# A change to a kernel

A Trainium2 kernel in raw Bass. Each change is traced through the code before it is run; then its result is given, and at the end why.

## The inputs

From the reference program:

~~~python
D_MODEL = 2048
BATCH = 1
SEQ = 256
DEPTH = 2
PLE_DIM = 256
EPS = 1e-6
QBLK = 128
NEG_INF = -1e30
BIG = 1e6
NSA_HEADS = 8
NSA_KV = 2
NSA_GROUP = NSA_HEADS // NSA_KV
NSA_HD = 128
CMP_STRIDE = 16
CMP_LEN = 2 * CMP_STRIDE
SEL_LEN = 64
SEL_TOPK = 16
WIN = 512
N_BRANCH = 3
DIFF_HEADS = 8
DIFF_QK = 64
DIFF_V = 2 * DIFF_QK
A_Q = NSA_HEADS * NSA_HD
A_KV = NSA_KV * NSA_HD
A_GATE = NSA_HEADS * N_BRANCH
B_QK = DIFF_HEADS * 2 * DIFF_QK
B_V = DIFF_HEADS * DIFF_V
ATTN_IN = A_Q + 6 * A_KV + A_GATE + 2 * B_QK + B_V
MIX_OUT = A_Q + B_V
LRU_W = D_MODEL
LRU_BLOCKS = 8
LRU_BW = LRU_W // LRU_BLOCKS
CONV_W = 4
LRU_C = 8.0
D_FF = -(-8 * D_MODEL // (3 * 256)) * 256
N_ATTN = (DEPTH + 1) // 2
N_REC = DEPTH // 2
kernel_name = "hybrid_nsa_diff_rglru_trunk"
~~~

The reference program's inputs, by name, type and shape:

~~~text
x: float32 [1, 256, 2048]
p: float32 [2, 1, 256, 256]
g_mix: float32 [2, 2048]
g_ffn: float32 [2, 2048]
g_ple: float32 [2, 2048]
g_final: float32 [2048]
w_in_attn: float32 [1, 2048, 5656]
cmp_pe_k: float32 [1, 32, 128]
cmp_w1_k: float32 [1, 32, 128, 128]
cmp_w2_k: float32 [1, 128, 128]
cmp_pe_v: float32 [1, 32, 128]
cmp_w1_v: float32 [1, 32, 128, 128]
cmp_w2_v: float32 [1, 128, 128]
diff_lq1: float32 [1, 64]
diff_lk1: float32 [1, 64]
diff_lq2: float32 [1, 64]
diff_lk2: float32 [1, 64]
diff_subln: float32 [1, 8, 128]
w_out_attn: float32 [1, 2048, 2048]
w_in_rec: float32 [1, 2048, 4096]
conv_w: float32 [1, 4, 2048]
conv_b: float32 [1, 2048]
lru_wa: float32 [1, 8, 256, 256]
lru_ba: float32 [1, 2048]
lru_wx: float32 [1, 8, 256, 256]
lru_bx: float32 [1, 2048]
lru_lambda: float32 [1, 2048]
w_out_rec: float32 [1, 2048, 2048]
w_ffn_gate: float32 [2, 2048, 5632]
w_ffn_up: float32 [2, 2048, 5632]
w_ffn_down: float32 [2, 5632, 2048]
w_ple_proj: float32 [2, 256, 2048]
w_ple_gate: float32 [2, 2048, 2048]
~~~

## The kernel

This version passes the check below. Parts that the changes do not touch are left out, as marked.

~~~python
from contextlib import ExitStack
import math
import numpy as np
import concourse.bass as bass
from concourse import mybir
F32 = mybir.dt.float32
F32R = mybir.dt.float32r
BF16 = mybir.dt.bfloat16
ALU = mybir.AluOpType
ACT = mybir.ActivationFunctionType
AX_X = mybir.AxisListType.X
P = 128
NT = 2
S = NT * P
D = 2048
KD = D // P
DFF = 5632
KF = DFF // P
CW = 512
# ... lines 20 to 22 left out
HEADS = 8
KVG = 4
HD = 128
NCMP = 15
CSTR = 16
DQK = 64
Q_A, KV_A, G_A = 0, 1024, 2560
Q_B, K_B, V_B = 2584, 3608, 4632
NGATE = 24
NEG = -1e30
BIGF = 3e38
LAM_INIT = 0.8 - 0.6 * math.exp(-0.3 * 0)
LRU_C = 8.0
NBLK = 8
XPAD = 260
W1_AT = [("gkvc", 1), ("kvsw", 0)]
START_BANKS = (4, 2)
FINAL = ((("v", 0, 1024), ("v", 1024, 2048)),
         (("v", 0, 512), ("a", 1280, 1664), ("v", 512, 1280), ("a", 1664, 2048)))
WARM_UP = (6, 6)
X_PARTS = (0, 256, 512, 1024, 1536, 2048)
START_ORDER = [("x", 0), ("w", 0), ("x", 1), ("w", 1)]
START_ORDER += [(kind, n) for n in range(2, 8) for kind in "wx"]
# ... lines 46 to 51 stand in the diff
        self.moved = moved
class Phase:
    def __init__(self, name, pairs, slots, kinds, src, cols, weight, first_turn=None, loop=False,
                 gain=None, dst=None, norm=None, stat=None):
        self.name, self.pairs, self.slots, self.kinds = name, pairs, slots, kinds
        self.src, self.cols, self.weight, self.loop = src, cols, weight, loop
        self.first_turn = first_turn
        self.gain, self.dst = gain, dst
        self.norm = norm
        self.stat = stat
def build_phases():
    resid = Kind("resid", "v", 2, True, moved=3)
    ph = []
    def attn(name, kinds, cols, first=False, slots=(8, 8)):
        ph.append(Phase(name, 1, slots, kinds, "B", cols, ("w_in_attn", "w_in_attn"),
                        first_turn=first, norm=0))
    qk = Kind("qk", "a", 2)
    vb = Kind("vb", "v")
    attn("qa", (qk, qk), (Q_A, Q_A + CW), first=True)
    attn("gkvc", (Kind("gates", "v", 2), Kind("kvc", "v", 2)), (G_A, KV_A), slots=(4, 8))
    attn("kvsw", (Kind("kvs", "v", 1), Kind("kvw", "v", 1)), (KV_A + CW, KV_A + 2 * CW))
    attn("qk0", (qk, qk), (Q_B, K_B))
    attn("qk1", (qk, qk), (Q_B + CW, K_B + CW))
    attn("vb", (vb, vb), (V_B, V_B + CW))
    for layer in range(2):
        if layer:
            ph.append(Phase("xb", 2, (8, 8), (Kind("xb", "v", 2),) * 2, "B", (0, CW),
                            ("w_in_rec",) * 2, first_turn=True, norm=3))
            ph.append(Phase("yb", 2, (8, 8), (Kind("yb", "a", 2),) * 2, "B", (D, D + CW),
# ... lines 81 to 84 left out
        ph.append(Phase(f"ffn{layer}", 11, (8, 8), (Kind("gate", "a"), Kind("up", "v", moved=11)), "A",
                        (0, 0), (f"w_gate{layer}", f"w_up{layer}"), first_turn=True, loop=True,
# ... lines 87 to 97 left out
    for p in ph:
        if p.name == "out0":
            turn, hi = turn + 8, hi + 8
        p.slot0, p.v0, p.turn0, p.hi0 = slot, dict(va), turn, hi
        p.per_slot = sum(p.slots)
        p.move0 = move
        p.turns, p.his = turn_no(p, p.pairs, 0) - turn, hi_no(p, p.pairs, 0) - hi
        p.per_v = {e: sum(k.evac == e for k in p.kinds) for e in "va"}
        slot += p.per_slot * p.pairs
        turn += p.turns
        hi += p.his
        move += sum(k.moved for k in p.kinds) if p.loop else p.kinds[0].moved
        for e in "va":
            va[e] += p.per_v[e] * p.pairs
    for a, b in zip([None] + ph[:-1], ph):
        b.before = a
    return ph
def slot_no(p, i, r, j):
    return i * p.per_slot + (p.slot0 + r * p.slots[0] + j)
def chunk_end(p, i, r):
    return slot_no(p, i, r, p.slots[r])
def evac_no(p, i, r):
    e = p.kinds[r].evac
    before = sum(k.evac == e for k in p.kinds[:r])
    return e, i * p.per_v[e] + (p.v0[e] + before + 1)
# ... lines 123 to 130 stand in the diff
    return p.turn0 + sum(banks_of(p, *c) for c in chunks_before(p, i, r))
def hi_no(p, i, r):
    return p.hi0 + sum(banks_of(p, *c) for c in chunks_before(p, i, r) if p.kinds[c[1]].split)
def moves_before(p, i, r):
    return i + p.move0 if p.loop else p.move0 + min(2 * i + r, p.kinds[r].moved)
def move_no(p, i, r):
    return moves_before(p, i, r) + 1
def two_before(p, i, r):
    if isinstance(i, int) and i == 0:
        return (p.before, p.before.pairs - 1, r) if p.before else None
    return (p, i - 1, r)
def slot_shape(p, r, j):
    if is_proj(p, j):
        return 0, 2, 0, CW
    if p.slots[r] == 4:
        return 4 * j, 4, 0, NGATE
    return 2 * j, 2, 0, CW
def is_last(p, i, r):
    return p.name == "ple1" and isinstance(i, int) and (i, r) == (1, 1)
def turn_slot(q, i, r):
    return 1 if q.name == "out1" and isinstance(i, int) and (i, r) == (0, 0) else 3
# ... lines 152 to 172 left out
def unit_at(t, lag):
    return AT_UNIT.index(t - lag) if t - lag in AT_UNIT else None
def trunk(nc, x, p, g_mix, g_ffn, g_ple, g_final, w_in_attn, cmp_pe_k, cmp_w1_k, cmp_w2_k,
# ... lines 176 to 181 left out
    with ctx:
# ... lines 183 to 198 left out
        stage = put("stage", [NT, CW])
# ... lines 200 to 232 left out
        qaT = at("qaT", [HEADS, S], F32, a_off)
# ... lines 234 to 259 left out
        xbT = at("xbT", [KD, XPAD], F32, s_off)
        xc = at("xc", [KD, S], F32, s_off + KD * XPAD * 4)
        yT = at("yT", [KD, S], F32, s_off + KD * XPAD * 4 + KD * S * 4)
        i_t = at("i_t", [2, 2, S], F32, s_off + KD * XPAD * 4 + 2 * KD * S * 4)
        gf = at("gf", [D], F32, s_off)
        fin = at("fin", [NT, D], F32, s_off + 8192)
        ps = ctx.enter_context(nc.psum_tensor("ps", [P, 8, CW], F32))
        TP, EX = 4, 6
        def sem(name):
            return ctx.enter_context(nc.semaphore(name))
        x_in = [sem(f"x_in{c}") for c in range(len(X_PARTS) - 1)]
        vec_in = sem("vec_in")
        p_in = sem("p_in")
        raw_in = [sem(f"raw_in{s}") for s in range(NRING)]
        hi_ready, lo_ready, w_used = sem("hi_ready"), sem("lo_ready"), sem("w_used")
        evac = {"v": sem("evac_v"), "a": sem("evac_a")}
        turned, turn_hi, turn_used = sem("turned"), sem("turn_hi"), sem("turn_used")
        tiles_turned, tiles_hi, tiles_ready = sem("tiles_turned"), sem("tiles_hi"), sem("tiles_ready")
        consts, ident_ready, gmix_in = sem("consts"), sem("ident_ready"), sem("gmix_in")
        pool_step = sem("pool_step")
        vrow_clear = sem("vrow_clear")
        sg_ready = sem("sg_ready")
        vec_turned, vec_ready = sem("vec_turned"), sem("vec_ready")
        p_turned, p_hi, p_ready = sem("p_turned"), sem("p_hi"), sem("p_ready")
        gcol_ready = sem("gcol_ready")
# ... lines 285 to 290 stand in the diff
        kz_clear = sem("kz_clear")
        scored, softmin, expd, prob_ready = sem("scored"), sem("softmin"), sem("expd"), sem("prob_ready")
        pT_made, pT_ready, pv_done, o_done = sem("pT_made"), sem("pT_ready"), sem("pv_done"), sem("o_done")
        sel_ready, z_clear, z_part, z_copied = (sem("sel_ready"), sem("z_clear"), sem("z_part"), sem("z_copied"))
        cz_ready, z_done, gelu_done, w2_done, kv_cmp = (sem("cz_ready"), sem("z_done"), sem("gelu_done"),
                                                        sem("w2_done"), sem("kv_cmp"))
        c_scored, c_shift, c_exp, c_prob = sem("c_scored"), sem("c_shift"), sem("c_exp"), sem("c_prob")
        c_T, c_Tr, c_pv, c_out = sem("c_T"), sem("c_Tr"), sem("c_pv"), sem("c_out")
        lam_dots, lam_exps = sem("lam_dots"), sem("lam_exps")
        sp_arg, sp_exp = sem("sp_arg"), sem("sp_exp")
        b_sq, b_ms, b_rms, o_ready = sem("b_sq"), sem("b_ms"), sem("b_rms"), sem("o_ready")
        conv_step = sem("conv_step")
        lru_in = [sem(f"lru_in{b}") for b in range(NBLK)]
        r_mm, r_sig, i_used = sem("r_mm"), sem("r_sig"), sem("i_used")
        r_exp, r_m, r_sqrt, r_h, r_hi, r_lo = (sem("r_exp"), sem("r_m"), sem("r_sqrt"), sem("r_h"),
                                               sem("r_hi"), sem("r_lo"))
        coef_ready, r_scan = sem("coef_ready"), sem("r_scan")
        ple_half, fin_part = sem("ple_half"), sem("fin_part")
        last_gate, last_half = sem("last_gate"), sem("last_half")
        gf_in, fin_ready, stored = sem("gf_in"), {"v": sem("fin_ready_v"), "a": sem("fin_ready_a")}, sem("stored")
        W = {"w_in_attn": w_in_attn[0], "w_out_attn": w_out_attn[0], "w_in_rec": w_in_rec[0],
             "w_out_rec": w_out_rec[0]}
# ... lines 313 to 318 left out
        W = {k: v.rearrange("(k p) n -> p k n", p=P) for k, v in W.items()}
# ... lines 320 to 322 left out
        def walk(run_chunk, after):
            prev = None
            for q in phases:
                run_chunk(q, 0, 0, prev)
                run_chunk(q, 0, 1, (q, 0, 0))
                prev = (q, q.pairs - 1, 1)
                if q.loop:
# ... lines 330 to 334 left out
            after(prev)
# ... lines 336 to 341 left out
        def tiles_of(t, c):
            return t[:, slice(4 * c, 4 * c + 4) if isinstance(c, int) else bass.ds(4 * c, 4), :]
        def column(q, i, r):
            return i if q.loop else 2 * i + r
        def finished_at(q, i, r, j, prev):
            c = None
            if j == 0 and prev and prev[0].slots[prev[2]] <= 9:
                c = two_before(q, i, r)
            elif j == 8 and q.slots[r] > 9:
                c = prev
            return c if c is not None and is_moved(*c) else None
# ... lines 353 to 359 left out
        def _(sp):
            def load_slot(q, i, r, j):
# ... lines 362 to 366 left out
                col = q.cols[r] + c0 + i * (CW if q.loop else 2 * CW)
                weight = q.weight[r].replace("gate", "proj") if is_proj(q, j) else q.weight[r]
                src = W[weight][:, k0:k0 + nk, bass.ds(col, w)]
                dst = raw[:, s, 0:nk * w].rearrange("p (k n) -> p k n", k=nk)
                sp.dma_start(dst, src).then_inc(raw_in[s], 16)
# ... lines 372 to 385 left out
            def load_x(n):
                cols = slice(X_PARTS[n], X_PARTS[n + 1])
# ... lines 388 to 394 left out
            def load_positions(kind, j):
                if kind and j == 0:
                    sp.wait_ge(vec_turned, 2)
                l = slice(4 * j, 4 * j + 4)
                sp.dma_start(w1[kind][:, l], (cmp_w1_k, cmp_w1_v)[kind][0][l].rearrange("l d e -> d l e")
                             ).then_inc(w1_in[kind], 16)
            def run_chunk(q, i, r, prev):
                for j in range(q.slots[r]):
                    if q.name == "qa" and r == 0 and j in X_AT:
                        load_x(X_AT[j])
                    load_slot(q, i, r, j)
                    if q.name == "qa" and r == 0 and j in VEC_AT:
                        load_vectors(*VEC_AT[j])
                    if q.name == "xb" and i == 0 and r == 1:
                        load_gates(q, j)
                    if (q.name, r) in W1_AT:
                        load_positions(W1_AT.index((q.name, r)), j)
                if q.name == "qa" and r == 1:
# ... lines 413 to 424 left out
            def after(prev):
# ... lines 426 to 473 left out
        def _(act):
# ... lines 475 to 483 left out
            def evacuate(q, i, r):
                kind = q.kinds[r].name
                if q.kinds[r].evac != "a" and kind != "ple":
                    return
                if not is_last(q, i, r):
                    act.wait_ge(w_used, chunk_end(q, i, r) - (kind == "ple"))
                act.wait_ge(rstd_ready, q.norm + 1)
                for m in range(NT):
                    acc = ps[:, 2 * r + m, :]
                    rs = rstd[:, q.norm, m:m + 1]
                    if kind == "gate":
                        if m == 0 and not (isinstance(i, int) and i == 0):
                            act.wait_ge(tiles_ready, move_no(q, i - 1, 1))
                        elif m == 0:
                            act.wait_ge(tiles_ready, q.move0)
                        ins = nc.scalar.activation(sg[:, m], acc, ACT.Silu, scale=rs)
                    elif kind == "ple":
                        if m == 0 and 2 * i + r > 0:
                            act.wait_ge(evac["v"], evac_no(q, i, r)[1] - 1)
                        if m == 0:
                            act.wait_ge(tiles_ready, moves_before(q, i, r))
                        ins = nc.scalar.activation(sg[:, m], acc, ACT.Sigmoid, scale=rs)
# ... lines 506 to 511 stand in the diff
            def turn_split(dst, k0, t0, gain, bank=4, banks=(0, 1)):
                for b in banks:
                    act.wait_ge(turned, t0 + (b + 1))
                    for f in range(2):
                        o = dst[0][:, k0 + 2 * b + f, :] if isinstance(k0, int) else \
                            dst[0][:, bass.ds(k0 + (2 * b + f), 1), :]
                        src = ps[:, bank + b, f * S:(f + 1) * S]
                        if gain is None:
                            ins = nc.scalar.activation(o, src, ACT.Copy)
                        else:
                            ins = nc.scalar.activation(o, src, ACT.Copy, scale=gain(k0 + 2 * b + f))
                    ins.then_inc(turn_hi, 1)
            def round_tiles(q, i, r):
                c = column(q, i, r)
                hi = X[q.dst][0]
                act.wait_ge(tiles_turned, move_no(q, i, r))
                if q.gain is None:
                    ins = nc.scalar.activation(tiles_of(hi, c), sgT, ACT.Copy)
                else:
                    for k in range(4):
                        ins = nc.scalar.activation(hi[:, 4 * c + k], sgT[:, k], ACT.Copy,
# ... lines 533 to 546 left out
            def aftermath(q, i, r):
                k = q.kinds[r]
                col = column(q, i, r)
                if k.split and banks_of(q, i, r):
                    g = (lambda kt: gain_ap(q.gain, kt)) if q.gain is not None else None
                    turn_split(X[q.dst], 4 * col, turn_no(q, i, r), g)
                if q.stat is not None:
                    done = evac["v"], evac_no(q, i, r)[1]
                    first = (ple_half, 4 * (q.name == "ple1") + col + 1) if k.name == "ple" else done
                    squares(q.stat, col, (first, done))
                    if col == 3:
                        root(q.stat)
            def run_chunk(q, i, r, prev):
                if not prev:
                    return
                in_attention = q.norm == 0 or q.name == "out0"
                for j in range(q.slots[r]):
                    if j == 7 and in_attention:
                        aftermath(*prev)
# ... lines 566 to 568 left out
                    if (c := finished_at(q, i, r, j, prev)) is not None:
                        round_tiles(*c)
                    if j == 1 and prev[0].slots[prev[2]] == 4:
                        aftermath(*two_before(q, i, r))
                    if j == turn_slot(q, i, r) + 4 and not in_attention:
                        aftermath(*prev)
                    if q.norm == 3 or q.name == "out1":
                        griffin(slot_no(q, i, r, j) - NRING - named["xb"].slot0)
                    if q.name == "qa" and j < 2:
# ... lines 578 to 582 left out
                    if q.name == "qa" and j == 2:
                        root(0)
                    if j == 3:
                        evacuate(*prev)
# ... lines 587 to 592 left out
            def after(prev):
                q, i, r = prev
                for m in range(NT):
# ... lines 596 to 599 left out
                    else:
                        act.wait_ge(last_gate, 1)
                        act.wait_ge(evac["v"], evac_no(q, i, r)[1] - 1)
                    nc.scalar.activation(sg[:, m], acc, ACT.Sigmoid, scale=rs).then_inc(sg_ready, 1)
                    nc.scalar.activation(tiny[:, 13 + m:14 + m], ident[:, 0:1], ACT.Sqrt)
                    if m:
                        act.wait_ge(evac["v"], evac_no(q, i, r)[1])
# ... lines 607 to 626 left out
            def attention(t):
# ... lines 628 to 633 left out
                if t == AT_GATES:
                    act.wait_ge(turn_used, turn_no(named["gkvc"], 0, 1))
                    nc.scalar.activation(gates_sb[:], gates_sb[:], ACT.Sigmoid).then_inc(gates_ready, 1)
                if t in AT_ZCOPY:
                    kind = AT_ZCOPY.index(t)
                    act.wait_ge(z_part, kind + 1)
                    act.wait_ge(z_clear, 1)
                    for q in range(NQ):
                        rows = slice(32 * q, 32 * q + 2 * NCMP)
                        ins = nc.scalar.activation(z_q[rows, kind], ps[rows, EX + kind, 0:HD], ACT.Copy)
                    ins.then_inc(z_copied, 1)
                if t - 1 in AT_ZSUM:
                    kind = AT_ZSUM.index(t - 1)
# ... lines 647 to 661 left out
                if (u := unit_at(t, 2)) is not None:
# ... lines 663 to 667 left out
                    else:
                        hd, m = divmod(u - 16, NT)
# ... lines 670 to 688 left out
                if t in AT_NORM:
                    g = AT_NORM.index(t)
# ... lines 691 to 693 left out
                for c in AT_OUT.get(t, ()):
                    turn_split(X["B"], 4 * c, named["out0"].turn0 - 8 + 2 * c,
                               lambda kt: gcol[:, kt:kt + 1])
            def griffin(t):
                n, off = divmod(t - AT_GATE, 4)
                if off == 0 and 0 <= n < NBLK:
# ... lines 700 to 702 left out
                    for g in range(2):
                        for e in range(2):
                            f = 2 * n + e
                            o = xbT[:, f, 0:S] if g == 0 else i_t[:, n % 2, e]
# ... lines 707 to 709 left out
                g, off = divmod(t - AT_EXP, 8)
                if off == 0 and 0 <= g < 4:
                    act.wait_ge(coef_ready, 1)
                    act.wait_ge(r_sig, 2 * g + 2)
                    for f in range(4 * g, 4 * g + 4):
                        nc.scalar.activation(decay[:, f], xbT[:, f, 0:S], ACT.Exp, scale=sp_t[:, 4, f:f + 1])
                        ins = nc.scalar.activation(th[:, f], xbT[:, f, 0:S], ACT.Tanh, scale=sp_t[:, 5, f:f + 1])
                    ins.then_inc(r_exp, 1)
                g, off = divmod(t - AT_SQRT, 8)
                if off == 0 and 0 <= g < 4:
                    act.wait_ge(r_m, g + 1)
                    nc.scalar.activation(xbT[:, 4 * g:4 * g + 4, 0:S], th[:, 4 * g:4 * g + 4], ACT.Sqrt
# ... lines 722 to 732 left out
            for kind, n in START_ORDER:
                if kind == "x":
                    c, b = divmod(n, 2)
                    turn_split(X["B"], 4 * c, 2 * c, lambda kt: gain_ap(0, kt), START_BANKS[c % 2], (b,))
                else:
                    split_slot(named["qa"], 0, 0, n)
            run(act, run_chunk, after)
        @block.vector
        def _(dve):
            steps = 0
            def step(ins):
                nonlocal steps
                steps += 1
                ins.then_inc(dve_step, 1)
                dve.wait_ge(dve_step, steps)
            def split_slot(q, i, r, j):
                t = slot_no(q, i, r, j)
                s = ring_place(t, j)
                _, nk, _, w = slot_shape(q, r, j)
                n = nk * w
                dve.wait_ge(hi_ready, t + 1)
                nc.vector.tensor_tensor(w_lo[:, s, 0:n], raw[:, s, 0:n], w_hi[:, s, 0:n].bitcast(F32),
                                        ALU.subtract).then_inc(lo_ready, 1)
            def evacuate(q, i, r):
                k = q.kinds[r]
                kind = k.name
                if k.evac != "v":
                    return
# ... lines 761 to 766 stand in the diff
                    nc.vector.tensor_copy(stage[0:NGATE, 0, 0:S], ps[0:NGATE, 2 * r, 0:S]
                                          ).then_inc(evac["v"], 1)
                    return
                if kind == "up":
                    dve.wait_ge(evac["a"], evac_no(q, i, 0)[1])
                if kind == "ple":
                    dve.wait_ge(sg_ready, 4 * (q.name == "ple1") + 2 * i + r + 1)
                for m in range(NT):
                    acc = ps[:, 2 * r + m, :]
                    rs = rstd[:, q.norm, m:m + 1] if q.norm is not None else None
                    if kind == "resid":
                        o = h[:, m, (2 * i + r) * CW:(2 * i + r + 1) * CW]
                        ins = nc.vector.tensor_tensor(o, acc, o, ALU.add)
                    elif kind == "ple":
                        c = 2 * i + r
                        nc.vector.tensor_tensor(stage[:, m], ps[:, EX + m, :], sg[:, m], ALU.mult
                                                ).then_inc(ple_step, 1)
                        dve.wait_ge(ple_step, 8 * (q.name == "ple1") + NT * c + m + 1)
                        o = h[:, m, c * CW:(c + 1) * CW]
                        ins = nc.vector.tensor_tensor(o, o, stage[:, m], ALU.add)
                        if m == 0:
                            ins.then_inc(ple_half, 1)
                    elif kind in ("kvs", "kvw"):
                        which = int(kind == "kvw")
                        nc.vector.tensor_scalar(vtok[:, which, m], acc[:, S:2 * S], rs, None, ALU.mult)
                        ins = nc.vector.tensor_scalar(stage[:, m, 0:S], acc[:, 0:S], rs, None, ALU.mult)
                    elif kind == "up":
                        ins = nc.vector.scalar_tensor_tensor(out=stage[:, m], in0=acc, scalar=rs, in1=sg[:, m],
                                                             op0=ALU.mult, op1=ALU.mult)
                    else:
                        o = {"xb": lambda: stage[:, m],
                             "kvc": lambda: stage[:, m],
                             "vb": lambda: vb_tok[:, m, r * CW:(r + 1) * CW]}[kind]()
                        ins = nc.vector.tensor_scalar(o, acc, rs, None, ALU.mult)
                ins.then_inc(evac["v"], 1)
            def turn_split(dst, k0, h0, gain, bank=4, banks=(0, 1)):
                for b in banks:
                    dve.wait_ge(turn_hi, h0 + (b + 1))
                    for f in range(2):
                        if isinstance(k0, int):
                            hi, lo = (dst[z][:, k0 + 2 * b + f, :] for z in range(2))
                        else:
                            hi, lo = (dst[z][:, bass.ds(k0 + (2 * b + f), 1), :] for z in range(2))
                        src = ps[:, bank + b, f * S:(f + 1) * S]
                        if gain is None:
                            ins = nc.vector.tensor_tensor(lo, src, hi.bitcast(F32), ALU.subtract)
                        else:
                            ins = nc.vector.scalar_tensor_tensor(
                                out=lo, in0=src, scalar=gain(k0 + 2 * b + f), in1=hi.bitcast(F32),
                                op0=ALU.mult, op1=ALU.subtract)
                    ins.then_inc(turn_used, 1)
            def turn_tiles(q, i, r, c):
                dve.wait_ge(evac["v"], evac_no(q, i, r)[1])
                col = column(q, i, r)
                rows = stage[:] if q.loop else h[:, :, col * CW:(col + 1) * CW]
                src = rows.rearrange("p m (k d) -> p k m d", k=4)[:, :, :, 32 * c:32 * c + 32]
                dst = sgT[32 * c:32 * c + 32].rearrange("p k (m t) -> p k m t", m=NT)
                for a in range(4):
# ... lines 825 to 830 stand in the diff
                dve.wait_ge(tiles_hi, move_no(q, i, r))
                if q.gain is None:
                    ins = nc.vector.tensor_tensor(tiles_of(lo, c), sgT, tiles_of(hi, c).bitcast(F32), ALU.subtract)
                else:
                    for k in range(4):
                        ins = nc.vector.scalar_tensor_tensor(
                            out=lo[:, 4 * c + k], in0=sgT[:, k], scalar=gain_ap(q.gain, 4 * c + k),
                            in1=hi[:, 4 * c + k].bitcast(F32), op0=ALU.mult, op1=ALU.subtract)
                ins.then_inc(tiles_ready, 1)
            def mean_square(stat):
                dve.wait_ge(ssq_ready, 4 * NT * (stat + 1))
                step(nc.vector.tensor_reduce(rstd[:, stat], ssq[:, stat], AX_X, ALU.add))
                nc.vector.tensor_scalar(rstd[:, stat], rstd[:, stat], 1.0 / D, EPS, ALU.mult, ALU.add
                                        ).then_inc(ms_ready, 1)
                dve.wait_ge(rms_ready, stat + 1)
                nc.vector.reciprocal(rstd[:, stat], rstd[:, stat]).then_inc(rstd_ready, 1)
                dve.wait_ge(rstd_ready, stat + 1)
            def aftermath(q, i, r):
                k = q.kinds[r]
                col = column(q, i, r)
                t0 = turn_no(q, i, r)
                banks = banks_of(q, i, r)
                if k.split and banks:
                    g = (lambda kt: gain_ap(q.gain, kt)) if q.gain is not None else None
                    turn_split(X[q.dst], 4 * col, hi_no(q, i, r), g)
                elif banks:
                    for b in range(banks):
                        dve.wait_ge(turned, t0 + b + 1)
                        if k.name == "gates":
                            nc.vector.tensor_scalar(gates_sb[:, b], ps[:, TP + (t0 + b) % 2, 0:NGATE],
                                                    rstd[:, 0, b:b + 1], None, ALU.mult).then_inc(turn_used, 1)
                            continue
                        src = ps[:, TP + (t0 + b) % 2, :].rearrange("p (f t) -> p f t", f=2)
                        c = 4 * r + 2 * b
                        g = 4 * (q.name == "qk1") + 2 * b
                        if k.name == "qk" and q.name != "qa" and r == 1:
                            for z, rows in enumerate((slice(0, DQK), slice(DQK, P))):
                                ins = nc.vector.tensor_copy(kz_pair(g)[rows, :, z, :], src[rows])
                            ins.then_inc(turn_used, 1)
                            continue
                        o = {"qa": lambda: qaT[:, c:c + 2],
                             "qk0": lambda: qbT[:, g:g + 2], "qk1": lambda: qbT[:, g:g + 2],
                             "gkvc": lambda: cmpT[:, 2 * b:2 * b + 2], "kvsw": lambda: kT[:, r],
# ... lines 874 to 885 stand in the diff
                    for f in range(4 * c, 4 * c + 4):
                        src = xbT[:, f, 3 - tap:3 - tap + S]
                        w = vecT[:, 1, 16 * (3 - tap) + f:16 * (3 - tap) + f + 1]
                        if tap == 0:
                            ins = nc.vector.tensor_scalar(xc[:, f], src, w, vecT[:, 1, 64 + f:65 + f],
                                                          ALU.mult, ALU.add)
                        else:
                            ins = nc.vector.scalar_tensor_tensor(out=xc[:, f], in0=src, scalar=w, in1=xc[:, f],
                                                                 op0=ALU.mult, op1=ALU.add)
                    ins.then_inc(conv_step, 1)
            def run_chunk(q, i, r, prev):
                if not prev:
                    return
                in_attention = q.norm == 0 or q.name == "out0"
                for j in range(q.slots[r]):
                    if j == 7 and in_attention:
                        aftermath(*prev)
                    if in_attention:
                        attention(slot_no(q, i, r, j) - NRING)
                    split_slot(q, i, r, j)
                    if j == 1 and prev[0].slots[prev[2]] == 4:
                        aftermath(*two_before(q, i, r))
                    if j == turn_slot(q, i, r) + 4 and not in_attention:
                        aftermath(*prev)
                    if q.name == "ple1" and i == 1 and r == 1 and 4 <= j < 7:
                        final_gain(j - 4)
                    if q.norm == 3 or q.name == "out1":
# ... lines 913 to 920 stand in the diff
                        split_tiles(*c)
                    if q.name == "ffn0" and isinstance(i, int) and r == 0 and j == 1:
                        dve.wait_ge(p_hi, 1)
                        for layer in range(2):
                            ins = nc.vector.tensor_tensor(
                                pT_lo[:, layer], ps[:, EX + layer, :].rearrange("p (k t) -> p k t", k=2),
                                pT_hi[:, layer].bitcast(F32), ALU.subtract)
                        ins.then_inc(p_ready, 1)
                if q.name == "xb" and i == 0 and r == 0:
                    dve.wait_ge(turned, named["xb"].turn0)
                    nc.vector.memset(xbT[:, :, 0:3], 0.0).then_inc(conv_step, 1)
                    dve.wait_ge(conv_step, 1)
            def after(prev):
                q, i, r = prev
                n, c, stat = evac_no(q, i, r)[1], 3, q.stat
                cols = slice(c * CW, (c + 1) * CW)
                for m in range(NT):
                    if m:
                        dve.wait_ge(w_used, chunk_end(q, i, r))
                    else:
                        dve.wait_ge(last_half, 1)
                    dve.wait_ge(sg_ready, 8 + m)
                    nc.vector.tensor_tensor(stage[:, m], ps[:, EX + m, :], sg[:, m], ALU.mult).then_inc(ple_step, 1)
                    dve.wait_ge(ple_step, 8 + NT * c + m + 1)
                    ins = nc.vector.tensor_tensor(h[:, m, cols], h[:, m, cols], stage[:, m], ALU.add)
                    if m:
                        ins.then_inc(evac["v"], 1)
                        dve.wait_ge(evac["v"], n)
# ... lines 949 to 965 left out
            def final_gain(c):
                cols = slice(c * CW, (c + 1) * CW)
                if c == 0:
                    dve.wait_ge(gf_in, 16)
                dve.wait_ge(evac["v"], evac_no(named["ple1"], c // 2, c % 2)[1])
# ... lines 971 to 1008 left out
            def window_halves(kind):
                dve.wait_ge(turn_used, named["kvsw"].turn0)
                for half in range(2):
                    for g in range(2):
                        src = cmpT[:, 2 * kind + g, CSTR * half:CSTR * half + NCMP * CSTR]
                        pe_l = vecT[:, 2, 32 * kind + CSTR * half:32 * kind + CSTR * (half + 1)]
                        ins = nc.vector.tensor_tensor(
                            cz[kind][:, half, g].rearrange("p (n l) -> p n l", l=CSTR),
                            src.rearrange("p (n l) -> p n l", l=CSTR),
# ... lines 1018 to 1044 left out
            def compressed_out(b):
                dve.wait_ge(c_pv, b + 1)
                for a in range(4):
                    mh = 4 * b + a
                    m, hd = divmod(mh, HEADS)
# ... lines 1050 to 1112 left out
            def attention(t):
# ... lines 1114 to 1151 left out
                if t in AT_NORM:
                    norm_heads(AT_NORM.index(t))
                for c in AT_OUT.get(t, ()):
                    turn_split(X["B"], 4 * c, named["out0"].hi0 - 8 + 2 * c, lambda kt: gcol[:, kt:kt + 1])
            def griffin(t):
                n, off = divmod(t - AT_GATE - 1, 4)
                if off == 0 and 0 <= n < NBLK:
                    dve.wait_ge(r_sig, n + 1)
                    x2 = xc[:, 2 * n:2 * n + 2]
                    nc.vector.tensor_tensor(x2, x2, i_t[:, n % 2], ALU.mult).then_inc(i_used, 1)
                g, off = divmod(t - AT_SQRT, 8)
                t4 = slice(4 * g, 4 * g + 4)
                if off == 0 and 0 <= g < 4:
                    dve.wait_ge(r_exp, g + 1)
                    step(nc.vector.tensor_tensor(xbT[:, t4, 0:S], decay[:, t4], decay[:, t4], ALU.mult))
                    nc.vector.scalar_tensor_tensor(out=th[:, t4], in0=xbT[:, t4, 0:S], scalar=1.0, in1=th[:, t4],
                                                   op0=ALU.add, op1=ALU.mult).then_inc(r_m, 1)
                g, off = divmod(t - AT_SCAN, 8)
                t4 = slice(4 * g, 4 * g + 4)
                if off == 0 and 0 <= g < 4:
                    dve.wait_ge(r_sqrt, g + 1)
                    dve.wait_ge(i_used, 2 * g + 2)
                    step(nc.vector.tensor_tensor(xc[:, t4], xbT[:, t4, 0:S], xc[:, t4], ALU.mult))
                    for f in range(4 * g, 4 * g + 4):
                        ins = nc.vector.tensor_tensor_scan(xbT[:, f, 0:S], decay[:, f], xc[:, f], 0.0,
                                                           ALU.mult, ALU.add)
                    ins.then_inc(r_scan, 1)
                if t in AT_PROD:
# ... lines 1180 to 1186 stand in the diff
                    t4 = slice(4 * g, 4 * g + 4)
                    dve.wait_ge(r_hi, g + 1)
                    nc.vector.tensor_tensor(X["B"][1][:, t4], xc[:, t4], X["B"][0][:, t4].bitcast(F32),
                                            ALU.subtract).then_inc(r_lo, 1)
            dve.wait_ge(vec_turned, 1)
            nc.vector.tensor_copy(vecT[:, 0, 0:32], ps[:, EX, 0:32]).then_inc(vec_ready, 1)
            dve.wait_ge(vec_ready, 1)
            for kind, n in START_ORDER:
                if kind == "x":
                    c, b = divmod(n, 2)
                    turn_split(X["B"], 4 * c, 2 * c, lambda kt: gain_ap(0, kt), START_BANKS[c % 2], (b,))
                else:
                    split_slot(named["qa"], 0, 0, n)
            dve.wait_ge(vec_turned, 2)
            nc.vector.tensor_copy(vecT[:].rearrange("p a b -> p (a b)")[:, 32:3 * P],
                                  ps[:, EX + 1, 32:3 * P]).then_inc(vec_ready, 1)
            dve.wait_ge(vec_ready, 2)
            dve.wait_ge(consts, 1)
            run(dve, run_chunk, after)
        @block.tensor
        def _(pe):
# ... lines 1208 to 1212 left out
            def transpose4(src, t0, tiles=4, first=None):
                if units_turned:
                    pe.wait_ge(pT_ready, units_turned)
                for f in range(tiles):
                    b = f // 2
                    if f % 2 == 0 and first is not None:
                        if t0 + b >= 4:
                            pe.wait_ge(turn_used, t0 + (b - 3))
                    elif f % 2 == 0:
                        pe.wait_ge(turn_used, t0 + (b - 1))
                    for m in range(NT):
                        bank = (t0 + b) % 2 if isinstance(t0, int) else b
                        o = ps[:, (TP + bank) if first is None else (first + b), (f % 2) * S + m * P:(f % 2) * S + (m + 1) * P]
                        ins = nc.tensor.transpose(o, src(m, f), ident[:])
                    if f % 2 == 1:
                        ins.then_inc(turned, 1)
            def multiply_slot(q, i, r, j, rows=range(NT)):
# ... lines 1230 to 1233 left out
                if j == 0:
                    pre = two_before(q, i, r)
                    if pre:
                        e, n = evac_no(*pre)
                        pe.wait_ge(evac[e], n)
                ple_p = is_proj(q, j)
                if ple_p:
                    pe.wait_ge(p_ready, 1)
                    if 2 * i + r:
                        pe.wait_ge(evac["v"], evac_no(q, i, r)[1] - 1)
                    layer = int(q.name[3])
                    xh, xl = pT_hi[:, layer], pT_lo[:, layer]
                else:
                    xh, xl = X[q.src]
                if q.first_turn and isinstance(i, int) and i == 0 and r == 0 and not ple_p:
                    if q.name == "out1":
                        pe.wait_ge(r_lo, j // 2 + 1)
                    elif q.before and (c := maker(q.before, (2 * j + 1) // 4)) and is_moved(*c):
                        pe.wait_ge(tiles_ready, move_no(*c))
                    elif q.before and q.name != "out0":
                        pe.wait_ge(turn_used, turn_no(*c) + j % 2 + 1)
                    else:
                        pe.wait_ge(turn_used, src_turn0(q) + bank_of_ktile(q, j) + 1)
                nkt = 2 if ple_p else (KF if q.src == "H" else KD)
                if q.kinds[r].name == "gates":
                    o = ps[0:NGATE, 2 * r, 0:S]
                    for k in range(k0, k0 + nk):
                        wk = slice((k - k0) * w, (k - k0 + 1) * w)
# ... lines 1262 to 1266 left out
                for m in rows:
                    o = ps[:, EX + m if ple_p else 2 * r + m, c0:c0 + w]
                    for k in range(k0, k0 + nk):
                        tok = slice(m * P, (m + 1) * P)
                        wk = slice((k - k0) * w, (k - k0 + 1) * w)
# ... lines 1272 to 1275 left out
                if NT - 1 in rows:
# ... lines 1277 to 1281 left out
            def turn(q, i, r):
                nonlocal banks_turned
                k = q.kinds[r]
                if not banks_of(q, i, r):
                    return
                e, n = evac_no(q, i, r)
                pe.wait_ge(evac[e], n)
                t0 = turn_no(q, i, r)
                banks_turned = t0 + k.banks
                if k.name == "gates":
                    for m in range(NT):
                        pe.wait_ge(turn_used, t0 + m - 1)
                        nc.tensor.transpose(ps[:, TP + (t0 + m) % 2, 0:NGATE], stage[0:NGATE, 0, m * P:(m + 1) * P],
# ... lines 1295 to 1298 left out
                else:
                    transpose4(lambda m, f: stage[:, m, f * P:(f + 1) * P], t0, tiles=2 * k.banks)
            def run_chunk(q, i, r, prev):
# ... lines 1302 to 1307 left out
                for j in () if late else range(0 if prev else 6, q.slots[r]):
                    multiply_slot(q, i, r, j)
                    if prev and j == turn_slot(q, i, r):
                        turn(*prev)
                    if q.norm == 0 or q.name == "out0":
                        attention(slot_no(q, i, r, j))
                    if q.norm == 3 or q.name == "out1":
                        griffin(slot_no(q, i, r, j) - named["xb"].slot0)
# ... lines 1316 to 1325 left out
            def after(prev):
                turn(*prev)
# ... lines 1328 to 1350 left out
            def compressed_scores(m):
                pe.wait_ge(kv_cmp, 1)
                for hd in range(HEADS):
                    mh = HEADS * m + hd
                    ins = nc.tensor.matmul(ps[:, EX + 1, 16 * mh:16 * mh + NCMP], qaT[:, hd, m * P:(m + 1) * P],
# ... lines 1356 to 1375 left out
            def score_unit(u):
# ... lines 1377 to 1380 left out
                if u in (0, 16, 24):
                    pe.wait_ge(turn_used, banks_turned)
                if u >= 16:
                    pe.wait_ge(kz_clear, 8)
                    hd, m = divmod(u - 16, NT)
# ... lines 1386 to 1390 left out
                for m, cols in enumerate(unit_parts(u)):
                    ins = nc.tensor.matmul(ps[:, EX, cols], qaT[:, u % HEADS, m * P:(m + 1) * P],
# ... lines 1393 to 1395 left out
            def turn_unit(u):
# ... lines 1397 to 1399 left out
                pe.wait_ge(turn_used, banks_turned)
# ... lines 1401 to 1406 left out
            def value_unit(v):
# ... lines 1408 to 1413 left out
                else:
# ... lines 1415 to 1417 left out
                    pe.wait_ge(evac["v"], named["vb"].v0["v"] + (v - 16) // 4 + 1)
# ... lines 1419 to 1429 left out
            def attention(t):
# ... lines 1431 to 1453 left out
                for c in AT_OUT.get(t, ()):
# ... lines 1455 to 1457 left out
                    t0 = named["out0"].turn0 - 8 + 2 * c
                    transpose4(lambda m, f: o_all[:, m, c * CW + f * P:c * CW + (f + 1) * P], t0)
                    banks_turned = t0 + 2
            def griffin(t):
                n, off = divmod(t - AT_GATE, 4)
# ... lines 1463 to 1468 left out
                else:
                    pe.wait_ge(evac["v"], named["xb"].v0["v"])
# ... lines 1471 to 1489 left out
            for j in range(6):
                multiply_slot(named["qa"], 0, 0, j)
# ... lines 1492 to 1498 left out
def unit_parts(u):
    if u < 16:
        return slice(0, P), slice(P, 3 * P)
    n = P * (u % NT + 1)
    return slice(0, n), slice(n, 2 * n)
# ... lines 1504 to 1512 left out
def src_turn0(q):
    return 0 if q.name == "qa" else q.turn0 - 8
def maker(p, c):
    return (p, c, 1) if p.loop else (p, *divmod(c, 2))
# ... lines 1517 to 1539 left out
~~~

## The check

Each version is built for the chip and then run in the instruction-level simulator with its race detector on. The run must end, and the outputs must be finite and agree with the reference within bounds. A version can fail by a data race, a semaphore race, a deadlock, NaN or inf, wrong values, a read of memory that it has not written, or a refusal by the build. The simulator fills memory that was never written with NaN and refuses most reads of bytes that still belong to an earlier tile.

## Change 1, to the kernel above

~~~diff
--- before.py
+++ after.py
@@ -46,6 +46,7 @@
 X_AT = {0: 0, 1: 1, 2: 2, 4: 3, 5: 4}
 VEC_AT = {4: (0, 2), 5: (2, 4), 6: (4, 7), 7: (7, 10)}
 PERIOD = 256
+TURNED_IN_PLACE = [("qa", 0), ("qa", 1), ("xb", 0), ("xb", 1), ("yb", 2)]
 class Kind:
     def __init__(self, name, evac, banks=0, split=False, moved=0):
         self.name, self.evac, self.banks, self.split = name, evac, banks, split
@@ -123,8 +124,14 @@
 def is_moved(p, i, r):
     k = p.kinds[r]
     return k.moved > 0 if p.loop else 2 * i + r < k.moved
+def place_no(p, i, r):
+    key = (p.name, 2 * i + r) if not p.loop else None
+    return TURNED_IN_PLACE.index(key) + 1 if key in TURNED_IN_PLACE else 0
+def places_before(p, i, r):
+    order = ("qa", "gkvc", "kvsw", "qk0", "qk1", "vb", "xb", "yb")
+    return sum((order.index(n), c) < (order.index(p.name), 2 * i + r) for n, c in TURNED_IN_PLACE)
 def banks_of(p, i, r):
-    return 0 if is_moved(p, i, r) else p.kinds[r].banks
+    return 0 if is_moved(p, i, r) or place_no(p, i, r) else p.kinds[r].banks
 def chunks_before(p, i, r):
     return [] if p.loop else [divmod(c, 2) for c in range(2 * i + r)]
 def turn_no(p, i, r):
@@ -285,6 +292,7 @@
         ssq_ready, ms_ready, rms_ready, rstd_ready = (sem("ssq_ready"), sem("ms_ready"),
                                                       sem("rms_ready"), sem("rstd_ready"))
         dve_step = sem("dve_step")
+        placed = sem("placed")
         ple_step = sem("ple_step")
         w1_in, w2_in, lam_in_sem = [sem("w1_in_k"), sem("w1_in_v")], sem("w2_in"), sem("lam_in")
         gates_ready = sem("gates_ready")
@@ -506,6 +514,8 @@
                     else:
                         if m == 0:
                             act.wait_ge(turned, turn_no(q, i, r))
+                            if places_before(q, i, r):
+                                act.wait_ge(placed, places_before(q, i, r))
                         ins = nc.scalar.activation(stage[:, m], acc, ACT.Copy if kind == "qk" else
                                                    ACT.Gelu_apprx_tanh, scale=rs)
                 ins.then_inc(sg_ready if kind == "ple" else evac["a"], 1)
@@ -761,6 +771,8 @@
                 dve.wait_ge(w_used, chunk_end(q, i, r))
                 if kind in ("gates", "kvc", "kvs", "kvw", "xb") or kind == "up" and isinstance(i, int):
                     dve.wait_ge(turned, turn_no(q, i, r))
+                if kind in ("gates", "kvc", "kvs", "kvw", "xb") and places_before(q, i, r):
+                    dve.wait_ge(placed, places_before(q, i, r))
                 if q.norm is not None and kind != "ple":
                     dve.wait_ge(rstd_ready, q.norm + 1)
                 if kind == "gates":
@@ -825,6 +837,21 @@
                     ins = nc.vector.transpose(dst[:, :, :, 32 * a:32 * a + 32], src[32 * a:32 * a + 32])
                 if c == 3:
                     ins.then_inc(tiles_turned, 1)
+            def turn_in_place(q, i, r, c):
+                dve.wait_ge(evac[q.kinds[r].evac], evac_no(q, i, r)[1])
+                col = 4 * (2 * i + r)
+                rows = slice(32 * c, 32 * c + 32)
+                src = stage[:].rearrange("p m (k d) -> p k m d", k=4)[:, :, :, 32 * c:32 * c + 32]
+                for a in range(4):
+                    o = {"qa": lambda: qaT[rows, col:col + 4, :],
+                         "xb": lambda: xbT[rows, col:col + 4, 3:3 + S],
+                         "yb": lambda: yT[rows, col:col + 4, :]}[q.name]()
+                    ins = nc.vector.transpose(
+                        o.rearrange("p k (m t) -> p k m t", m=NT)[:, :, :, 32 * a:32 * a + 32], src[32 * a:32 * a + 32])
+                if c == 3:
+                    ins.then_inc(placed, 1)
+                    if q.name == "xb":
+                        conv(2 * i + r)
             def split_tiles(q, i, r):
                 c = column(q, i, r)
                 hi, lo = X[q.dst]
@@ -874,12 +901,16 @@
                              "xb": lambda: xbT[:, 8 * i + c:8 * i + c + 2, 3:3 + S],
                              "yb": lambda: yT[:, 8 * i + c:8 * i + c + 2]}[q.name]()
                         nc.vector.tensor_copy(o, src).then_inc(turn_used, 1)
-                if k.name == "xb":
+                if k.name == "xb" and not place_no(q, i, r):
                     conv(2 * i + r)
                 if q.stat is not None and col == 3:
                     mean_square(q.stat)
             def conv(c):
-                dve.wait_ge(turn_used, named["xb"].turn0 + 2 * c + 2)
+                i, r = divmod(c, 2)
+                if place_no(named["xb"], i, r):
+                    dve.wait_ge(placed, place_no(named["xb"], i, r))
+                else:
+                    dve.wait_ge(turn_used, turn_no(named["xb"], i, r) + 2)
                 for tap in range(4):
                     if tap:
                         dve.wait_ge(conv_step, 1 + 4 * c + tap)
@@ -913,8 +944,12 @@
                         griffin(slot_no(q, i, r, j) - NRING - named["xb"].slot0)
                     if q.name == "qa" and j == 2:
                         mean_square(0)
+                    if j < 4 and q.name == "gkvc" and r == 1:
+                        turn_in_place(*two_before(q, i, r), j)
                     if j == 3:
                         evacuate(*prev)
+                    if 4 <= j < 8 and place_no(*prev):
+                        turn_in_place(*prev, j - 4)
                     if 4 <= j < 8 and is_moved(*prev):
                         turn_tiles(*prev, j - 4)
                     if (c := finished_at(q, i, r, j - 1, prev)) is not None:
@@ -1180,7 +1215,10 @@
                     g = AT_PROD[t]
                     t4 = slice(4 * g, 4 * g + 4)
                     dve.wait_ge(r_scan, g + 1)
-                    dve.wait_ge(turn_used, named["yb"].turn0 + 2 * (g + 1))
+                    if place_no(named["yb"], *divmod(g, 2)):
+                        dve.wait_ge(placed, place_no(named["yb"], *divmod(g, 2)))
+                    else:
+                        dve.wait_ge(turn_used, turn_no(named["yb"], *divmod(g, 2)) + 2)
                     nc.vector.tensor_tensor(xc[:, t4], xbT[:, t4, 0:S], yT[:, t4], ALU.mult).then_inc(r_h, 1)
                 if t in AT_SPLIT:
                     g = AT_SPLIT[t]
~~~

### Trace

1. Hunks in order.
 - `TURNED_IN_PLACE` names five chunks: qa 0, qa 1, xb 0, xb 1, yb 2.
 - `place_no` and `places_before` are added. `banks_of` gives 0 for those chunks, so every `turn_no` and `turn0` after them shifts.
 - Semaphore `placed` is added.
 - The ACT write of `stage` for qk/yb waits on `placed`.
 - The DVE write of `stage` for gates/kvc/kvs/kvw/xb waits on `placed`.
 - `turn_in_place` does DVE 32x32 transposes from `stage` into `qaT`, `xbT`, `yT`.
 - `aftermath` and `conv` are re-gated, and conv 0 and 1 move into `turn_in_place`.
 - `run_chunk` calls it at j 4..7, or at j 0..3 of gkvc r=1.
 - The product waits for yT chunk g on `placed` or `turn_used`.

2. Numbering. `place_no` gives qa0=1, qa1=2, xb0=3, xb1=4, yb2=5. `places_before` gives qa0 0, qa1 1, gkvc through vb 2, xb0 2, xb1 3, xb2 and xb3 4, yb0..yb2 4, yb3 5. Could `order.index` raise for another phase? The ACT call sits in the branch for qk and yb kinds, and the DVE call is filtered to gates, kvc, kvs, kvw and xb. All those phases are in `order`. For loop phases `key` is None, which is not in the list, so a register `i` is never compared.

3. Bank counts. qa loses 4 banks, xb loses 4, yb loses 2. All are even, so the parity in `TP + (t0 + b) % 2` holds. `turn` on PE returns at `if not banks_of(q, i, r)`. ACT's `aftermath` for these kinds has no split, and DVE's has no banks. Increments and expectations shrink together. The gates transposes start two chunks' worth lower: if gkvc.turn0 is 8, m=0 waits `turn_used` 7 before reusing bank 4, last read as turn 4 of the start. That wait covers it.

4. qa by hand. In qa r=1, j=3, ACT evacuates qa0 into `stage`, having waited `w_used`. DVE at j=4..7 waits `evac["a"]` and runs c=0..3, four transposes each; the last increments `placed` to 1. ACT evacuates qa1 in gkvc r=0, j=3, after `placed` 1. gkvc r=0 has only 4 slots, so the 4..7 window never opens there. The special line `if j < 4 and q.name == "gkvc" and r == 1` uses `two_before(q, 0, 1)` = (qa, 0, 1), which is correct, and reaches `placed` 2 at j=3. The gates evacuation stands below it in the same slot and waits for 2, so it is not a self-deadlock.

5. Is the transpose geometry right? Source partitions 32a..32a+31 are tokens of half m, and columns k*128+32c.. are features. The output has partitions 32c.., column k and token m*128+32a... That is `x[token, feature]` moved to `[feature, token]`, in the same form as `turn_tiles`. The blocks are 32x32, as the Trainium skill's VectorE page on transpose paths requires. The `xbT` output has k step 260 and m step 128, three free dims, no more than the source already has. It starts 12 bytes in, a multiple of 4. The columns are qa 0..3 and 4..7, xb 0..3 and 4..7, yb2 8..11. The old indices `4*r+2*b` and `8*i+c` cover the same columns.

6. Readers of `qaT`. The printed score code waits `turn_used, banks_turned` at u=0, and `compressed_scores` waits `kv_cmp`. Neither waits on `placed`. Does that leave a race? qa1 is written at gkvc r=1, j<=3. The gates `turn_used` increments are issued by the same strict-FIFO DVE queue in the j=7 aftermath, and kT and cmpT copies follow later still. FIFO issue alone does not prove visibility to a following instruction. The order here comes from PE's wait on those `turn_used` increments, which sit on DVE compute instructions behind the transposes. The placed writes are thus complete first. Scores need kT from kvsw, so their `turn_used` target lies above gkvc's.

7. `stage` reuse after the last in-place chunks. xb1 evacuation waits `placed` 3, xb2 waits 4, and xb3 waits `turned` turn0+2, which is xb2's PE transposes. yb0 waits for xb3's `turned` count. yb1 and yb2 wait `turned` turn0+2 and +4. yb3 waits `turned` turn0+4 and `placed` 5, which DVE posts in yb(1,1), j=7. ACT evacuates yb3 in the next phase at j=3. Every write has both its PE and DVE readers behind a wait.

8. conv. xb0 is transposed in xb(0,1), j 4..7. The memset of `xbT[:, :, 0:3]` came at the end of xb(0,0) with `conv_step` 1. At c=3 conv(0) waits `placed` 3, then taps wait 2, 3, 4. conv(1) runs in xb(1,0) with `placed` 4. conv(2) comes from `aftermath` with `turn_no(xb,1,0)+2` = turn0+2, and conv(3) with turn0+4. PE produces exactly two banks per chunk, so these are met. `conv_step` order 0,1,2,3 is kept, and `and not place_no` stops a double conv.

9. A position change: conv(0) used to run before `griffin` in slot j=7 and now runs after it. Could DVE's `r_sig` wait in that same slot need this conv? That would require AT_GATE + 1 + NRING = 15 slots past xb.slot0. AT_GATE and NRING are not printed. PE's gate slot for n=0 must itself follow evacuation and conv of a chunk ending at slot 8, and DVE looks ahead by NRING, so an equality would need an unusually early gate. It stays open, but small.

10. Product waits. g=0 waits turn0+2, g=1 turn0+4, g=2 `placed` 5, g=3 `turn_no(yb,1,1)+2` = turn0+6. PE makes 2+2+0+2 = 6 turns, so all are reachable. The same order question arises if `AT_PROD` puts g=2 no later than yb(1,1), j=7, since `griffin` precedes `turn_in_place` there. The dictionary is left out. The old wait was met at that slot's aftermath, so only an exact coincidence would turn into a deadlock.

11. New waits on ACT. DVE at j=4 waits for ACT's evacuation at j=3 of the same chunk, and ACT reaches that with waits on PE and on DVE work of earlier slots. No cycle appears. `sgT` is untouched, and `placed` has one incrementer. Old contents under `a_off`, `xbT` and `yT` are left out. Each new write follows a `w_used` wait for the whole chunk just multiplied, through `evac`, so PE reads before that are finished; non-PE users of that space cannot be checked.

12. Weighing. No printed line yields a fault. The riskiest new access is PE's read of `qaT` without its own `placed` wait. It is closed by the `turn_used` increments PE waits for, which sit on DVE compute instructions issued behind the transposes. What remains is a slot coincidence in steps 9 and 10, which would be a deadlock. The forecast is a pass.

Verdict before the run: it passes the check (chance of passing: 83 in 100).

### Result

The version passed the check. It also gave the right result on a Trainium2 chip.

## Why change 1 passed

A near version failed with a data race:

~~~text
RaceCondition: Single-core race (core 0)
WRITE(stage_53) without proper synchronization with prior op READ(stage_53) which is DVE instruction #95, but this WRITE is only synchronized with DVE instructions through #93.
Prior Instruction I-4211 : DVE StreamTranspose wait:S[evac_a]>=2 out=[dt.float32@qaT_85_set+1024:[[2048, 32], [128, 8], [1, 32]]] in=[dt.float32@stage_53_set:[[1024, 32], [128, 4], [512, 2], [1, 32]]] 
Current Instruction I-4239 : DVE TensorCopy wait:S[rstd_ready]>=1 out=[dt.float32@stage_53_set:[[1024, 24], [1, 256]]] in=[dt.float32@ps_set:[[4096, 24], [1, 256]]]  update:S[evac_v]++1
~~~

From that version to this one:

~~~diff
--- before.py
+++ after.py
@@ -128,8 +128,7 @@
     key = (p.name, 2 * i + r) if not p.loop else None
     return TURNED_IN_PLACE.index(key) + 1 if key in TURNED_IN_PLACE else 0
-def places_before(p, c):
-    order = {"qa": 0, "xb": 1, "yb": 2}
-    return sum((order[n], k) < (order.get(p.name, 0 if p.name == "qa" else 1), c if p.name in order else 0)
-               for n, k in TURNED_IN_PLACE)
+def places_before(p, i, r):
+    order = ("qa", "gkvc", "kvsw", "qk0", "qk1", "vb", "xb", "yb")
+    return sum((order.index(n), c) < (order.index(p.name), 2 * i + r) for n, c in TURNED_IN_PLACE)
 def banks_of(p, i, r):
     return 0 if is_moved(p, i, r) or place_no(p, i, r) else p.kinds[r].banks
@@ -516,5 +515,6 @@
                         if m == 0:
                             act.wait_ge(turned, turn_no(q, i, r))
-                            act.wait_ge(placed, places_before(q, 2 * i + r))
+                            if places_before(q, i, r):
+                                act.wait_ge(placed, places_before(q, i, r))
                         ins = nc.scalar.activation(stage[:, m], acc, ACT.Copy if kind == "qk" else
                                                    ACT.Gelu_apprx_tanh, scale=rs)
@@ -772,4 +772,6 @@
                 if kind in ("gates", "kvc", "kvs", "kvw", "xb") or kind == "up" and isinstance(i, int):
                     dve.wait_ge(turned, turn_no(q, i, r))
+                if kind in ("gates", "kvc", "kvs", "kvw", "xb") and places_before(q, i, r):
+                    dve.wait_ge(placed, places_before(q, i, r))
                 if q.norm is not None and kind != "ple":
                     dve.wait_ge(rstd_ready, q.norm + 1)
~~~

The easiest break is reuse of `stage` inside gkvc r=1. Slots j=0..3 run `turn_in_place(*two_before(q, i, r), j)`, sixteen DVE transposes that read qa1 out of `stage`. Directly below, at j=3, `evacuate(*prev)` writes the gates with `tensor_copy(stage[0:NGATE, 0, 0:S], ...)`, on the same engine.

The other gates waits do not cover those reads. `turned` no longer counts qa1, because `banks_of` gives 0 for it, and `w_used` and `rstd_ready` come from earlier work. The line that orders them is `dve.wait_ge(placed, places_before(q, i, r))`, with value 2, met by the `placed` increment on the last transpose.

The near version lacked that line in DVE's `evacuate`. Its message names exactly this pair: I-4211, a StreamTranspose waiting `evac_a>=2` with output at `qaT` +1024 (column 4, so qa1, and rows of c=0), against I-4239, a TensorCopy 24 partitions by 256. DVE was synchronized only through #93, and the read was #95. The changed `places_before` does not decide it: the old and new forms both give 2 for gkvc.

The rule, from the message, is that program order on DVE does not order a write after a read there. The Trainium skill's VectorE page measures stale same-engine reads after writes. The near version on a chip: not run.

The trace in hindsight. The forecast was right. The wait that decided it is the one in step 4: DVE's own wait for `placed` 2 in the gates evacuation, placed below the transposes that post it. Step 12 ranked PE's read of `qaT` as riskiest, while the near run failed on the `stage` write; the line closes only the `stage` write, since PE's read is ordered by the `turn_used` increments it waits for. Steps 9 and 10 left slot coincidences open because `AT_GATE`, `NRING` and `AT_PROD` are not printed; the pass settles that neither deadlocks. The end of step 6, on scores needing `kT`, and step 11's remark on other users of the reused space also leaned on left-out lines; the pass shows no race there.

To carry over. When a buffer's reader moves from PE to DVE, check that every later writer of the buffer, DVE's own included, is ordered behind the new reader's completion by a wait or an explicit drain, since the old `turned` count no longer covers it.
